# A change to a kernel

A Trainium2 kernel in Tile. Each change is traced through the code before it is run; then its result is given, and at the end why.

## The inputs

From the reference program:

~~~python
D_MODEL = 1024
BATCH = 1
SEQ = 1024
DEPTH = 1
DEC_BATCH = 8
DEC_SEQ = 8
PAST_LEN = 4096
PAGE_SIZE = 128
HEAD_DIM = 64
ATTN_W = D_MODEL // 2
CONV_W = D_MODEL // 4
POOL_W = D_MODEL - ATTN_W - CONV_W
MIX_W = ATTN_W + CONV_W + POOL_W
N_Q_HEADS = ATTN_W // HEAD_DIM
N_KV_HEADS = 2
Q_PER_KV = N_Q_HEADS // N_KV_HEADS
KV_W = N_KV_HEADS * HEAD_DIM
N_BRANCH = 3
CONV_HEADS = CONV_W // HEAD_DIM
CONV_K = 3
CONV_BUF = CONV_K - 1
POOL_WINDOWS = (2, 4, 8, 16)
POOL_GROUPS = len(POOL_WINDOWS)
POOL_GW = POOL_W // POOL_GROUPS
POOL_BUF = max(POOL_WINDOWS) - 1
CMP_BLOCK = 32
CMP_STRIDE = 16
SLC_BLOCK = 64
N_SLC = 16
WINDOW = 512
SLC_QBLOCK = 64
WIN_QBLOCK = 128
FFN_HIDDEN = -(-(8 * D_MODEL) // (3 * 256)) * 256
IN_WIDTHS = (ATTN_W,) + (KV_W,) * 6 + (N_Q_HEADS * N_BRANCH,) + (CONV_W,) * 3 + (POOL_W,)
IN_W = sum(IN_WIDTHS)
IN_SPLITS = tuple(np.cumsum(IN_WIDTHS)[:-1].tolist())
EPS = 1e-6
NEG = -1e30
FORCE = 1e4
ATTN_SCALE = HEAD_DIM ** -0.5
~~~

The reference program's inputs, by name, type and shape:

~~~text
x_prompt: float32 [1, 1024, 1024]
x_sample: float32 [8, 8, 1024]
cache_nsa_kv: float32 [1, 320, 128, 4, 2, 64]
state_win_kv: float32 [1, 8, 512, 2, 2, 64]
state_conv: float32 [1, 8, 2, 256]
state_pool: float32 [1, 8, 15, 256]
page_table: int32 [8, 32]
c_prompt: float32 [1, 1024]
c_sample: float32 [8, 1024]
norm_mix: float32 [1, 1024]
norm_ffn: float32 [1, 1024]
w_ada: float32 [1, 1024, 6144]
b_ada: float32 [1, 6144]
w_in: float32 [1, 1024, 2328]
w_out: float32 [1, 1024, 1024]
q_norm: float32 [1, 64]
k_norm: float32 [1, 3, 64]
cmp_pe: float32 [1, 2, 32, 64]
cmp_w1: float32 [1, 2, 2048, 64]
cmp_w2: float32 [1, 2, 64, 64]
conv_w: float32 [1, 3, 256]
conv_bias: float32 [1, 256]
pool_w: float32 [1, 4, 64, 64]
pool_scale: float32 [1, 256]
w_up: float32 [1, 1024, 5632]
w_down: float32 [1, 2816, 1024]
~~~

## The kernel

This version passes the check below. Parts that the changes do not touch are left out, as marked.

~~~python
from contextlib import ExitStack
import concourse.bass as bass
import concourse.tile as tile
from concourse import mybir
from concourse._compat import with_exitstack
F32 = mybir.dt.float32
F32R = mybir.dt.float32r
BF16 = mybir.dt.bfloat16
I32 = mybir.dt.int32
AF = mybir.ActivationFunctionType
OP = mybir.AluOpType
AX = mybir.AxisListType
PSUM = bass.MemoryType.PSUM
DRAM = bass.MemoryType.DRAM
P = 128
D = 1024
KT = D // P
SEQ = 1024
NB = 8
NT = 8
NS = NB * NT
T = SEQ + NS
CHUNKS = [(0, 384), (384, 384), (768, 320)]
HALF = 272
QUARTERS = [(HALF * c, HALF) for c in range(4)]
PRODUCTS = (4, 5, 2, 1, 3, 7, 6)
DOWN = ((1, 2), (3, 4), (5, 6), (7, 8), (9,), (0, 10))
# ... lines 28 to 34 left out
NPOOL = 320
# ... lines 36 to 40 left out
EARLY = 3
PACE = 0.5
EPS = 1e-6
ORDER = ["q0", "q1", "q2", "q3", "ks", "kw", "kc", "vc", "cg0", "ch0", "bg0", "cg1", "ch1", "bg1", "p0", "p1"]
# ... lines 45 to 55 left out
class Kernel:
# ... lines 57 to 62 left out
    def use(self, eng, cost, ready=0.0, table=None):
        if table is not None and table != self.table:
            self.table = table
            cost += 1.3
        self.t[eng] = max(self.t[eng], ready) + cost
        return self.t[eng]
    def spawn(self, prio, gen):
        self.tasks.append([prio if callable(prio) else lambda: prio, 0.0, gen])
# ... lines 71 to 83 left out
    def hold(self, test):
        n = 0
        while not test():
            n += 1
            assert n < 100000
            yield self.t["pe"] + 0.25
# ... lines 90 to 95 left out
    def give(self, tag, t):
        self.free[tag].append(t)
    def bank_of(self, tag):
        while not self.free[tag] or min(self.free[tag]) > self.t["pe"]:
            yield self.ready(tag)
        return self.take(tag)
# ... lines 102 to 123 left out
    def mm3(self, out, a, b, start, stop, chain=False):
        self.mm(out, a[0], b[0], start, False, chain)
        self.mm(out, a[0], b[1], False, False, chain)
        return self.mm(out, a[1], b[0], False, stop, chain)
# ... lines 128 to 134 left out
    def combine(self, out, a, b, op, n, ready=0.0, eng=None):
        cost = {"dve": 0.06 + n * 0.00107, "pool": 0.06 + n * 0.0023}
        if eng is None:
            eng = min(cost, key=lambda e: max(self.t[e], ready) + cost[e])
        (self.nc.vector if eng == "dve" else self.nc.gpsimd).tensor_tensor(out, a, b, op=op)
        return self.use(eng, cost[eng], ready) + 0.1
    def split(self, hi, lo, src, n, ready=0.0, eng="dve"):
# ... lines 142 to 153 left out
    def pool(self, name, side="right", **kw):
        return self.tc.tile_pool(name=name, bufs=1, side=side, reuse_waits="tile", **kw)
    def constants(self):
# ... lines 157 to 159 left out
        self.dram = self.ctx.enter_context(self.tc.tile_pool(name="dram", bufs=1, space=DRAM))
        def load(name, shape, dt=F32):
            t = c.tile(shape, dt, name="c_" + name)
            nc.gpsimd.dma_start(t, i[name])
            return t
        self.pt = c.tile([1, NB * PAGES], I32, name="pt")
        nc.sync.dma_start(self.pt, i["ptab"])
        self.load = load
# ... lines 168 to 183 left out
    def constants2(self):
        nc, c, load = self.nc, self.c, self.load
# ... lines 186 to 194 left out
        self.mod = c.tile([P, 6, KT, 9], F32, name="mod")
# ... lines 196 to 232 left out
    def constants3(self, c):
        nc = self.nc
        with self.pool("ctmp") as tp:
# ... lines 236 to 274 left out
            hi = tp.tile([P, 8], F32, name="hi")
# ... lines 276 to 288 left out
    def ada_rounds(self, pool, rs, bufs, eng, tag, margin=0.0):
        nc = self.nc
        steps = [(r, kq) for r in rs for kq in range(4)]
        W = {}
        def load(i):
            if i < len(steps):
                r, kq = steps[i]
                W[i] = []
                for g in range(4):
                    t = pool.tile([P, 2, 256], F32, name="wada", bufs=bufs)
                    self.ada_load = eng.dma_start(t, self.i["wada"][r * 4 + g, :, kq * 2:kq * 2 + 2, :])
                    W[i].append(t)
                W[i].append(self.use("dma", 2.9, self.t["pe"]) + 2.5)
            self.ada_loaded = i + 1
# ... lines 303 to 337 left out
    def square_sum(self, pool, ss, x, k, n, ready, width=384, eng="dve"):
        nc = self.nc
        sq = ss if k == 0 else pool.tile([P, width], F32, name="n_t", bufs=3)
        nc.scalar.activation(sq[:, :n], x, AF.Square)
        r = self.use("act", 0.09 + n * 0.00084, ready, table="silu")
        if k:
            r = self.combine(ss[:, :n], ss[:, :n], sq[:, :n], OP.add, n, r, eng)
        return r + 0.1
    def norm_load(self, c, x):
        c0, n = CHUNKS[c]
        self.x_load = self.nc.sync.dma_start(x, self.i["xT"][:, :, c0:c0 + n])
        return x, self.use("dma", n * 4096 / 380e3, self.t["pe"]) + 2.0
    def norm_scale(self, pool, c, rs, x, r, tag="b"):
# ... lines 351 to 354 left out
        if c == 2:
            ss = pool.tile([P, 384], F32, name="n_ss")
# ... lines 357 to 422 left out
        acc = yield from self.bank_of("b")
# ... lines 424 to 491 left out
        src = uv.rearrange("p v (n g c) -> p v g n c", g=2, c=8)
# ... lines 493 to 503 left out
    def compress_prompt(self, pool):
        nc = self.nc
        yield from self.hold(lambda: self.cmp_done == EARLY)
        raw = self.stream_tile()
        dst = raw.rearrange("p n (v k g c) -> p v g n k c", v=2, k=KT, g=2)
        src = self.kcv[:, :, 0:SEQ].rearrange("p v (n c k q) -> p v q n k c", n=8, c=8, k=KT)
# ... lines 510 to 578 left out
    def weights(self, pool, srcs, bufs=2, raw_bufs=2, lo_eng="dve"):
        nc = self.nc
        st = {"l": 0, "s": 0, "g": 0, "raw": {}, "hl": {}}
        def load():
            i = st["l"]
            if i < len(srcs):
                t = pool.tile([P, D], F32, name="w_raw", bufs=raw_bufs)
                nc.sync.dma_start(t, srcs[i])
                st["raw"][i] = (t, self.use("dma", 1.45, self.t["pe"]) + 2.0)
                st["l"] += 1
        def split():
            i = st["s"]
            if i < len(srcs):
# ... lines 592 to 594 left out
                hi = pool.tile([P, D], F32R, name="w_hi", bufs=bufs)
                lo = pool.tile([P, D], F32R, name="w_lo", bufs=bufs)
# ... lines 597 to 608 left out
        acc = self.bank()
# ... lines 610 to 613 left out
    def token_loads(self):
        for half in range(2):
            raw = self.stream_tile().rearrange("p a b -> p (a b)")[:, 0:1120].rearrange("p (k m) -> p k m", k=4)
            self.nc.sync.dma_start(raw, self.i["wtok"][:, half * 4:half * 4 + 4])
            self.wt_raw.append((raw, self.use("dma", 1.5, self.t["pe"]) + 2.0))
    def token_part(self, pool, h):
        nc = self.nc
        hi = pool.tile([P, KT, 280], F32R, name="wt_hi")
        lo = pool.tile([P, KT, 280], F32R, name="wt_lo")
        yield from self.hold(lambda: self.wt_raw)
        for half, (raw, at) in enumerate(self.wt_raw):
# ... lines 625 to 647 left out
    def head_norm(self, pool, out, acc, n, gain, tag="b", done=None):
# ... lines 649 to 665 left out
    def conv_steps(self, pool, j):
# ... lines 667 to 696 left out
        def bg(ch, acc):
# ... lines 698 to 700 left out
            nc.gpsimd.dma_start(self.mix_d[:, 4 + j, c0:c0 + n], ys[ch][:, :n])
        return cg, ch_, bg
    def pooling_steps(self, pool, j):
# ... lines 704 to 710 left out
        E = L + NB * 23
# ... lines 712 to 715 left out
        def step(ch, acc):
            c0, n = CHUNKS[ch]
            np_ = min(n, SEQ - c0)
            nc.scalar.activation(e[:, 15 + c0:15 + c0 + np_], acc[:, :np_], AF.Copy)
            if np_ < n:
                nc.scalar.activation(es[:, :, 15:], acc[:, np_:n].rearrange("p (b t) -> p b t", t=NT), AF.Copy)
            r = self.use("act", 0.3 + n * 0.00083, self.t["pe"])
            if ch == 2:
                self.spawn(0, finish(r))
        def finish(r):
# ... lines 726 to 742 left out
            for g, sg in enumerate((s, s2)):
# ... lines 744 to 747 left out
                nc.vector.tensor_tensor(f[r_], f[r_], e[r_, 15:31], op=OP.subtract)
                nc.vector.scalar_tensor_tensor(e[r_, 15:], sg[r_, 15:], iw, e[r_, 15:], op0=OP.mult, op1=OP.subtract)
                nc.vector.tensor_copy(e[r_, 15:31], f[r_])
            yield self.use("dve", 4.0) + 0.3
            for c0, n in CHUNKS:
# ... lines 753 to 757 left out
                y = pool.tile([P, 384], F32, name="py")
                nc.scalar.activation(y[:, :n], m[:, :n], AF.Copy, scale=self.poolsc[:, j:j + 1])
                self.use("act", 0.22 + n * 0.001, self.t["pe"])
                nc.scalar.dma_start(self.mix_d[:, 6 + j, c0:c0 + n], y[:, :n])
            self.pooled += 1
        return step
    def input_projection(self, h):
        nc = self.nc
        yield from self.hold(lambda: self.ada_loaded >= 8)
        zp_ = self.pool("zout", "left")
        zp = zp_.__enter__()
        self.vt = zp.tile([P, 9, 256], F32, name="vt_")
        self.gates = zp.tile([P, 9, 24], F32, name="gates")
        self.vcp = zp.tile([64, P], F32, name="vcp")
# ... lines 772 to 778 stand in the diff
        self.ada_pool = self.ada2.__enter__()
        with self.pool("z", "left") as z, self.pool("hn") as hn:
            load, split, get = self.weights(z, [self.i["win"][ORDER.index(n)] for n in order], raw_bufs=2, bufs=2)
            def tiles(names, step):
                for nm in names:
                    w = get()
                    load()
# ... lines 786 to 794 left out
            def qk(nm, ch, acc, c0, n):
# ... lines 796 to 801 left out
                self.spawn(0, self.head_norm(hn, out, acc, n, gain, done=done))
            load()
            load()
            split()
            self.spawn(0.5, self.late_ada())
            with self.pool("pre") as pp:
                self.spawn(0.6, self.up_weights_ahead(pp, 0))
                yield from tiles(["kc", "vc"], kcv)
                yield from self.hold(lambda: self.formed == 1)
            nc.gpsimd.dma_start(self.o["kcvcT"], self.kcv)
            z0 = self.z_steps
            self.spawn(lambda: 0.9 if self.octets <= PACE * (self.z_steps - z0) else 1.5, self.compress_more())
# ... lines 814 to 818 left out
            with self.pool("pooling") as pl:
                self.pooled = 0
                for j, names in ((0, ["ks"]), (1, ["kw"])):
# ... lines 822 to 824 left out
                    yield from self.hold(lambda: self.pooled > j)
            with self.pool("pre") as pp:
                self.spawn(0.6, self.up_weights_ahead(pp, 1))
                yield from tiles(["q0", "q1", "q2", "q3"], qk)
                yield from self.hold(lambda: self.formed == 2)
            yield from self.hold(lambda: self.prompt_at and self.heads == 18 and 5 in self.ada_at)
        self.ada2.__exit__(None, None, None)
    def up_weights_ahead(self, pool, j):
        nc = self.nc
        raw = pool.tile([P, 2, D], F32, name="p_raw")
        for x in range(2):
            nc.sync.dma_start(raw[:, x], self.i["wup"][j, x])
        at = self.use("dma", 2.9, self.t["pe"]) + 2.0
        src = self.up_operands(raw[:, 0], raw[:, 1])
        last = None
        for y, x in enumerate(PRODUCTS):
# ... lines 841 to 843 left out
            if len(src[x]) == 3:
                v = t[:, 1].bitcast(F32)
                at = self.combine(v, *src[x], 512, at, "pool")
# ... lines 847 to 863 left out
    def prompt_attention(self, pool):
        units = [(j, half, br) for j in range(8) for half in range(2) for br in ("slc", "win")]
        self.acc = None
        yield self.stacks_at
        for u, (j, half, br) in enumerate(units):
            if half == 0 and br == "slc":
                if j:
                    self.query_parts(self.query_pool, j)
            yield from self.hold(lambda: self.v_done >= u - 1)
# ... lines 873 to 878 stand in the diff
        nc, qs = self.nc, self.qs
        nc_ = 8 * j + 7
        ns = (j + 1) * P
        w0 = max(0, j - 4) * P
        nw = ns - w0
        zc = self.m_cmp[:, 56 - 8 * j:56 - 8 * j + nc_]
        if br == "slc":
            kj, off = 0, (0 if j < 7 else 64)
            seg = [(1, 64 - off, ns)] + ([(0, 0, nc_)] if j < 7 else [])
            lo, hi, mask, m0 = off, 64 + ns, self.m_slc, SEQ - ns - 64
        else:
            kj, off = 1, 64 + w0
            seg = [(2, 0, nw)] + ([(0, nw, nc_)] if j == 7 else [])
            lo, hi = 64 + w0, 64 + ns
            mask, m0 = (self.m_edge, -64 - w0) if j >= 4 else (self.m_slc, SEQ - ns - 64)
        cut = [lo, hi] if hi - lo <= 512 else [lo, lo + (hi - lo + 127) // 128 * 64, hi]
# ... lines 895 to 905 left out
        Pt = pool.tile([P, 4, SEQ], F32, name="P", bufs=2)
        ready = 0.0
        K = self.K[kj]
        for hl in range(2):
# ... lines 910 to 912 left out
            for x, (pieces, parts) in enumerate(banks):
                S = []
                for g in range(2):
                    S.append((yield from self.bank_of("S")))
                def score(g, a, p0, n, z):
                    s = slice(64 * g, 64 * g + 64)
                    return self.mm(S[g][:, p0:p0 + n], qs[z == 2][s, r], K[z == 1][s, a:a + n], z == 0, z == 2)
                self.together([lambda v=(g, *piece, z): score(*v) for piece in pieces for z in range(3) for g in (1, 0)])
                for g in range(2):
                    t[g] = self.t["pe"] + 0.1
                    for (y, col, p0, n, mk) in parts:
                        z = x if y == 0 else 0
                        nc.vector.tensor_tensor_reduce(out=Pt[:, 2 * g + hl, col:col + n], in0=S[g][:, p0:p0 + n], in1=mk,
# ... lines 926 to 928 left out
                    self.give("S", t[g])
# ... lines 930 to 949 left out
        self.spawn(0, self.values(pool, u, j, half, br, Pt, seg, ready + 0.1))
    def values(self, pool, u, j, half, br, Pt, seg, ready):
# ... lines 952 to 963 left out
        yield from self.hold(lambda: self.v_done == u)
        if br == "slc":
            self.acc = yield from self.bank_of("a")
# ... lines 967 to 1010 left out
        self.v_done = u + 1
# ... lines 1012 to 1025 left out
    def sample_select(self, pool, p, st):
# ... lines 1027 to 1038 left out
        S = yield from self.bank_of("S")
# ... lines 1040 to 1134 left out
    def sample_attention(self, pool):
# ... lines 1136 to 1143 left out
        for u in range(36):
            p, x = divmod(u, 9)
            st = sts[p]
            if x == 0 and p < 3:
                if p > 0:
                    yield from self.hold(lambda: self.combined >= p)
                self.spawn(1, self.sample_select(pool, p + 1, sts[p + 1]))
            yield from self.hold(lambda: "at" in st and u in self.loads and self.u_done >= u - 1)
            kv, at, src = self.loads.pop(u)
            yield max(at, st["at"])
            S = yield from self.bank_of("S")
            for b2 in range(2):
                self.mm(S[self.rows(b2), 0:512], self.qb[:, 2 * p + b2], kv[:, b2, :, 0:P], True, True)
# ... lines 1157 to 1159 left out
            if x < 8:
                i1 = st["bias"][:, 8 * x:8 * x + 8][:, :, None].to_broadcast([P, 8, 64])
                nc.vector.tensor_tensor_reduce(out=v(e), in0=v(S[:, 0:512]), in1=i1, scale=-1.0, scalar=3e38,
                                               op0=OP.add, op1=OP.min, accum_out=st["nm"][:, nx:nx + 1])
            else:
                nc.vector.tensor_tensor_reduce(out=e, in0=S[:, 0:512], in1=self.m_win, scale=-1.0, scalar=3e38,
                                               op0=OP.add, op1=OP.min, accum_out=st["nm"][:, nx:nx + 1])
            t = self.use("dve", 0.63, self.t["pe"] + 0.1)
            self.give("S", t)
# ... lines 1169 to 1171 left out
            self.spawn(2, self.sample_values(pool, u, st, kv, e, nx, t + 0.2, src))
            yield 0.0
    def sample_values(self, pool, u, st, kv, e, nx, ready, src):
        yield ready
        tr = yield from self.bank_of("S")
# ... lines 1177 to 1180 left out
        self.give("S", r)
        yield r
        o = yield from self.bank_of("a")
# ... lines 1184 to 1187 left out
        self.give("a", self.evac(st["part"][:, nx], o[:, 0:P], P))
# ... lines 1189 to 1191 left out
        if u % 9 == 8:
            yield from self.hold(lambda: self.u_done >= u + 1)
            yield from self.sample_combine(pool, st, u // 9)
    def sample_combine(self, pool, st, p):
# ... lines 1196 to 1198 left out
        ds_ = pool.tile([P, 4], F32, name="cs", bufs=2)
# ... lines 1200 to 1217 left out
        tr = yield from self.bank_of("S")
# ... lines 1219 to 1225 left out
        self.give("S", self.use("dve", 0.4, self.t["pe"]))
        nc.sync.dma_start(self.mix_d[:, 0:4, SEQ + 16 * p:SEQ + 16 * p + 16],
                            mo.rearrange("p r b t -> p r (b t)"))
        self.combined = p + 1
    def attention(self, ap, kp_, opened):
        self.masks(ap)
        self.use("dve", 1.0)
        yield from self.key_stacks()
        self.query_parts(ap, 0)
        with self.tc.issue_after(self.last_scale.ins):
            self.constants3(ap)
# ... lines 1237 to 1242 stand in the diff
        share = lambda: 1.9 + 0.4 * (self.cmp_done - EARLY) / (NB - EARLY)
        self.spawn(share, self.compress(cp, batches, 0))
# ... lines 1245 to 1250 stand in the diff
        nc.vector.scalar_tensor_tensor(out[:, :np_], acc[:, :np_], gate[:, m, 0:1], x[:, :np_], op0=OP.mult, op1=OP.add)
        if np_ < n:
            r = lambda a: a[:, np_:n].rearrange("p (b t) -> p b t", t=NT)
            tmp = pool.tile([P, NB, NT], F32, name="r_t", bufs=2)
            nc.vector.tensor_tensor(tmp, r(acc), gate[:, m, 1:9][:, :, None].to_broadcast([P, NB, NT]), op=OP.mult)
            nc.vector.tensor_tensor(r(out), r(x), tmp, op=OP.add)
        return self.use("dve", 0.13 + np_ * 0.00104 + (0.27 if np_ < n else 0), self.t["pe"] + 0.1)
    def halves(self, a):
        return a.rearrange("p (k m) -> p k m", m=P)
    def piece(self, pool, src, ready, eng="dve", names=("w_hi", "w_lo"), bufs=9):
        hi = pool.tile([P, 512], F32R, name=names[0], bufs=bufs)
        lo = pool.tile([P, 512], F32R, name=names[1], bufs=bufs)
        v = (lambda a: a) if len(src.shape) == 2 else self.halves
        r = self.split(v(hi), v(lo), src, 512, ready, eng)
        return hi, lo, r
    def weight_load(self, pool, src):
        t = pool.tile([P, D], F32, name="w_raw", bufs=3)
        self.nc.sync.dma_start(t, src)
# ... lines 1269 to 1276 stand in the diff
            if todo:
                raw.append(self.weight_load(wp, self.i["wout"][todo.pop(0)]))
        def split():
# ... lines 1280 to 1291 stand in the diff
                c, k0, t, at = mx.pop(0)
                for k in range(2):
                    hi = pool.tile([P, HALF], F32R, name="mh", bufs=17)
                    lo = pool.tile([P, HALF], F32R, name="ml", bufs=17)
                    r = self.split(hi, lo, t[:, k], HALF, at)
                    parts[c, k0 + k] = (hi, lo, r)
                fetch()
        fetch()
        load()
        for _ in range(3):
            fetch()
        load()
        split()
        mix(4)
        load()
        xq = [(c, k) for c in range(4) for k in range(4)]
        def x_load(n=2):
            for c, k in xq[:n]:
                dst, src = x1["load"](c, k)
# ... lines 1311 to 1316 stand in the diff
                w = ws.pop(0)
                load()
                for c in cs:
                    yield max(w[0][2], parts[c, 0][2])
                    acc = self.bank()
                    for k in range(KT):
                        wk = [self.halves(a)[:, k % 4] for a in w[k // 4][:2]]
                        self.mm3(acc[:, :HALF], wk, parts[c, k][:2], k == 0, k == KT - 1)
                    if c == cs[-1]:
                        split()
                    xv = x1["at"](c, m)
                    r = self.residual(xv, acc[:, :HALF], m, c * HALF, HALF, self.mod[:, 2], xv, nt)
                    nc.sync.dma_start(self.x1_d[:, m, c * HALF:c * HALF + HALF], xv)
# ... lines 1330 to 1337 stand in the diff
        nc = self.nc
        c0, n = QUARTERS[ch]
        np_ = min(n, SEQ - c0)
        yield ready
        yield from self.hold(lambda: ch < 2 or self.products >= 3 * (ch - 2) + 1)
        m = yield from self.bank_of("b")
        self.mm(m[:, :n], self.mean_d, ss, True, True)
        rs = nt.tile([P, HALF], F32, name="n_rs")
        nc.scalar.activation(rs, m[:, :n], AF.Sqrt, bias=self.eps[:, 0:1])
        r = self.use("act", 0.4, self.t["pe"], table="sqrt")
        self.give("b", r)
        nc.vector.reciprocal(rs, rs)
        yield self.use("dve", n * 0.0066 + 0.1, r) - 0.5
        s, sh = self.s2, self.mod[:, 3]
        for x in range(KT):
            k = x // 2 + x % 2 * 4
            t = x1["at"](ch, k)
            nc.vector.tensor_tensor(t, t, rs, op=OP.mult)
            r = self.use("dve", n * 0.00107 + 0.06)
            if np_ < n:
                v = t[:, np_:n].rearrange("p (b t) -> p b t", t=NT)
                nc.vector.tensor_tensor(v, v, s[:, k, 1:9][:, :, None].to_broadcast([P, NB, NT]), op=OP.mult)
                nc.vector.tensor_tensor(v, v, sh[:, k, 1:9][:, :, None].to_broadcast([P, NB, NT]), op=OP.add)
                r = self.use("dve", 0.3)
            nc.scalar.activation(t[:, :np_], t[:, :np_], AF.Identity, scale=s[:, k, 0:1], bias=sh[:, k, 0:1])
            self.h2_at[ch, k] = self.use("act", 0.22 + n * 0.001, r)
            if x % 2:
                yield self.t["dve"] - 1.0
        self.n2_done += 1
    def operands(self, pool, nt, p, i, x1, H):
        if p:
            hi, lo = [pool.tile([P, 7, HALF], F32R, name=f"b_{x}{i}") for x in ("hi", "lo")]
            hi, lo = [[a[:, y] for y in range(7)] for a in (hi, lo)]
        else:
            if i == 0:
                self.first = [[pool.tile([P, 4, HALF], F32R, name=f"b_{x}{y}") for x in ("hi", "lo")] for y in range(7)]
            hi, lo = [[self.first[y][x][:, i] for y in range(7)] for x in range(2)]
        at = [self.h2_at[2 * p + c, i + 4 * h] for h in range(2) for c in range(2)]
        yield max(at) - 1.0
        B = {(h, c): x1["at"](2 * p + c, i + 4 * h) for h in range(2) for c in range(2)}
        B11, B12, B21, B22 = B[0, 0], B[0, 1], B[1, 0], B[1, 1]
        src = {4: (B21, B11, OP.subtract), 5: (B22,), 2: (B11,), 1: (B11, B22, OP.add), 3: (B12, B22, OP.subtract),
               7: (B21, B22, OP.add), 6: (B11, B12, OP.add)}
        H[p, i] = (hi, lo)
        for y, x in enumerate(PRODUCTS):
            t, r = src[x][0], max(at)
            if len(src[x]) == 3:
                t = nt.tile([P, HALF], F32, name="b_t", bufs=3)
                r = self.combine(t, *src[x], HALF, r)
            self.op_at[p] = self.split(hi[y], lo[y], t, HALF, r)
# ... lines 1388 to 1390 left out
    def up_operands(self, ra, rb):
        A11, A12 = ra[:, 0:512], ra[:, 512:1024]
        A21, A22 = rb[:, 0:512], rb[:, 512:1024]
        return {4: (A22,), 5: (A11, A12, OP.add), 2: (A21, A22, OP.add), 1: (A11, A22, OP.add), 3: (A11,),
                7: (A12, A22, OP.subtract), 6: (A21, A11, OP.subtract)}
    def unit_weights(self, wp, n, raw, out):
        nc = self.nc
        while n not in raw:
            yield 0.0
        if isinstance(raw[n], int):
            for y in range(7):
                parts = [wp.tile([P, 512], F32R, name=nm, bufs=9) for nm in ("w_hi", "w_lo")]
                for x in range(2):
                    nc.sync.dma_start(parts[x].bitcast(F32), self.w_d[raw[n], :, y, x])
                out.append((*parts, self.use("dma", 1.45, self.t["pe"]) + 2.0))
                yield
            return
        (ra, ta), (rb, tb) = raw[n]
        src = self.up_operands(ra, rb)
        for x in PRODUCTS:
            t, r = src[x][0], max(ta, tb)
            if len(src[x]) == 3:
                t = wp.tile([P, 512], F32, name="w_s", bufs=2)
                r = self.combine(t, *src[x], 512, r)
            out.append(self.piece(wp, t, r))
# ... lines 1416 to 1468 left out
    def down_operands(self, pool, j, p, g, r):
# ... lines 1470 to 1474 left out
        T = {}
        def form(x, a, b):
            u, v = {5: ("A", 0), 6: ("A", 1), 7: ("C", 0), 4: ("C", 1)}[x]
            if v == 0:
                T[u] = pool.tile([P, 2, HALF], F32, name="f_T", bufs=2)
# ... lines 1480 to 1504 left out
    def ffn(self, wp, fp, H, state, ahead):
# ... lines 1506 to 1512 left out
        raw = {}
        def load(n):
            if n < len(runs):
                j = runs[n][0]
                raw[n] = j if j < AHEAD_W else tuple(self.weight_load(wp, self.i["wup"][j, x]) for x in range(2))
        load(0)
        W = []
# ... lines 1520 to 1524 left out
        for n, (j, ps) in enumerate(runs):
# ... lines 1526 to 1549 left out
            W = nxt
            if n == NH // 2:
                self.tc.keep_in_program_order(self.nc.sync.dma_start(self.o["winKV"], self.i["swinKV"]))
    def down_weights(self, group, h, pool, names, bufs, out):
        nc = self.nc
        src = self.i["wdown"].rearrange("(k z) p d -> z p k d", z=2)
        ks, q = group
        R, at = [], 0.0
# ... lines 1558 to 1567 left out
        def combine(t, a, b, op, r):
            if t is None:
                t = view(self.wts.tile([P, 512], F32, name="w_s", bufs=2))
            return t, self.combine(t, a, b, op, n, r, "pool")
        s1, r1 = combine(None, A21, A22, OP.add, at)
        s2, r2 = combine(None, s1, A11, OP.subtract, r1)
        for x in (1, 2, 6, 5, 4, 7, 3):
            t, r = {1: (A11, at), 2: (A12, at), 4: (A22, at), 6: (s2, r2)}.get(x, None) or ((s1, r1) if x == 5 else (s3, r3) if x == 7 else (s2, r2))
            hi = pool().tile([P, 512], F32R, name=names[0], bufs=bufs)
            lo = pool().tile([P, 512], F32R, name=names[1], bufs=bufs)
# ... lines 1578 to 1584 left out
    def down_tokens(self, pool, steps, out):
        raw, todo = [], [v for v in steps if v[2] == len(DOWN) - 1]
        def load(n):
            for ks, q, e, p, x in todo[:n]:
                t = self.dp.tile([P, 2, HALF], F32, name="g_raw", bufs=3)
                self.nc.sync.dma_start(t[:, p:], self.g_r[:, p, STORED[x], p:])
                raw.append((t, self.use("dma", 0.75 - 0.37 * p, self.t["pe"]) + 2.0))
            del todo[:n]
# ... lines 1593 to 1621 left out
    def down_plan(self):
        groups = [(slice(g[0], g[-1] + 1, max(1, g[-1] - g[0])), len(g)) for g in DOWN]
# ... lines 1624 to 1639 left out
    def down_step(self, d, v):
        groups, W, G, plan, tok = d
# ... lines 1642 to 1652 left out
    def down_run(self, d, dp):
        nc = self.nc
        groups, W, G, plan, tok = d
# ... lines 1656 to 1662 left out
        def x1_load():
            for h, c in x1q[:2]:
                n = min(HALF, SEQ - c * HALF)
                self.x_first = nc.sync.dma_start(x2[c][:, 4 * h:4 * h + 4, :n],
                                                 self.x1_d[:, 4 * h:4 * h + 4, c * HALF:c * HALF + n])
# ... lines 1668 to 1670 left out
        last = len(groups) - 1
        def done(m, c):
            t = x2[c][:, m]
            if c == 3:
                v = t[:, n3:].rearrange("p (b t) -> p b t", t=NT)
                nc.vector.tensor_tensor(v, v, self.mod[:, 5, m, 1:9][:, :, None].to_broadcast([P, NB, NT]), op=OP.mult)
# ... lines 1677 to 1679 left out
        for e, (_, q) in enumerate(groups):
            for h in range(2):
                for p in range(2):
                    bank, part = {}, {}
                    if e == 1 and h == p == 0:
                        with self.tc.issue_after(self.last_share.ins):
                            nc.scalar.dma_start(xs, self.x1_d[:, :, SEQ:])
                    for x in DOWN_PRODUCTS:
                        for i in range(2):
# ... lines 1689 to 1694 left out
                            for z in range(q):
                                s = slice(256 * z + P * i, 256 * z + P * i + P)
                                self.mm3(acc, (w[0][:, s], w[1][:, s]), (g[0][:, z], g[1][:, z]), new and z == 0,
                                         z == q - 1, not new)
                            ma, mb, c0, c1 = 4 * h + i, 4 * h + 2 + i, 2 * p, 2 * p + 1
                            add = lambda m, c, v: self.combine(x2[c][:, m], x2[c][:, m], v[0], OP.add, HALF, v[1], "pool")
# ... lines 1701 to 1722 left out
                            while plan and plan[0][0] <= slot:
                                with self.tc.issue_after(self.last_share.ins) if slot < 42 else ExitStack():
                                    self.down_step(d, plan.pop(0)[1])
                            yield 0.0
    def tail(self):
# ... lines 1728 to 1734 left out
        wp = self.wts = wt_.__enter__()
        p0_ = self.pool("p0")
        p0 = p0_.__enter__()
        nt_ = self.pool("nt")
        nt = nt_.__enter__()
        xb_ = [self.pool(f"x1b{i}") for i in range(4)]
        xb = {}
        for i in reversed(range(4)):
            pool = xb_[i].__enter__()
            xb[i] = pool.tile([P, 2, 2, HALF], F32, name="x1b")
        xa_ = self.pool("x1a")
        xa = xa_.__enter__()
        xa = [xa.tile([P, KT, HALF], F32, name=f"x1a{c}") for c in range(2)]
# ... lines 1748 to 1754 stand in the diff
            yield from self.hold(lambda: self.n2_done >= 2)
            for i in range(4):
                yield from self.operands(p0, nt, 0, i, x1, H)
            xa_.__exit__(None, None, None)
            state["p0"] = True
        self.spawn(0.5, first_pair())
        with self.pool("out", "left") as op:
            yield from self.output_projection(wp, op, nt, x1, None)
        f_ = self.pool("ffn", "left")
        fp = f_.__enter__()
        p1_ = []
        def second_pair():
            yield from self.hold(lambda: self.n2_done >= 4 and state["p0"])
            for i in range(4):
                p1_.append(self.pool(f"p1{i}", "left"))
                pool = p1_[-1].__enter__()
                yield from self.operands(pool, nt, 1, i, x1, H)
# ... lines 1772 to 1774 left out
            self.gs = p1_[-1].__enter__()
            state["p1"] = True
        self.spawn(0.5, second_pair())
        d = self.down_plan()
        self.d_w = {}
        opened = []
        def close():
            p0_.__exit__(None, None, None)
            opened.append(self.pool("down_g"))
            self.d_tok = self.down_tokens(opened[0].__enter__(), d[4], d[2])
        state["close"] = close
        def down_first():
            plan = d[3]
            while plan and plan[0][0] <= 0:
# ... lines 1789 to 1791 left out
                self.down_step(d, plan.pop(n)[1])
# ... lines 1793 to 1802 left out
        opened[0].__exit__(None, None, None)
        wt_.__exit__(None, None, None)
    def front(self, h):
# ... lines 1806 to 1808 left out
        def begin(pool, c, x):
            rs = pool.tile([P, 384], F32, name="n_rs", bufs=2)
            xs[c] = self.norm_load(c, x())
            self.spawn(0.4 + 0.1 * c, self.norm_scale(pool, c, rs, *xs[c]))
            self.spawn(0.4 + 0.1 * c, self.modulate(c, xs[c][0], h[c][0], h[c][1], self.h_at[c]))
        with self.pool("norm") as np_:
            with self.pool("ada") as ap:
# ... lines 1816 to 1819 left out
                x1 = self.kv.rearrange("p v t -> p (v t)")[:, 0:KT * CHUNKS[1][1]]
                with self.tc.issue_after(self.ada_load.ins):
                    begin(np_, 1, lambda: x1.rearrange("p (k t) -> p k t", k=KT))
# ... lines 1823 to 1826 left out
            with self.pool("norm2") as n2:
                with self.tc.issue_after(self.ada_load.ins):
                    begin(n2, 2, lambda: n2.tile([P, KT, CHUNKS[2][1]], F32, name="x2"))
                self.x_loaded = True
                yield from self.hold(lambda: len(self.h_done) == 3)
    def build(self):
        nc = self.nc
        self.ada_at = {}
        self.h_at = [[0.0] * KT for _ in CHUNKS]
# ... lines 1836 to 1842 stand in the diff
        self.octets = self.z_steps = 0
        self.h_done = set()
        self.cmp_done = self.heads = self.v_done = self.u_done = 0
        self.ada_done = self.x_loaded = False
        self.ada_loaded = 0
        self.wt_raw = []
        self.tok_last = None
        self.constants()
        st_ = self.pool("stream", "left")
        self.stream = st_.__enter__()
        cp_ = self.pool("cmp", "left")
        self.cp = cp = cp_.__enter__()
        kp_ = self.pool("kv")
        kp = kp_.__enter__()
        self.kv = kp.tile([P, 4, T], F32, name="kv_")
        self.ksw, self.kcv = self.kv[:, 0:2], self.kv[:, 2:4]
        self.kcp = kp.tile([P, 64], F32, name="kcp")
        hp_ = self.pool("h")
        hp = hp_.__enter__()
# ... lines 1862 to 1867 stand in the diff
        self.post_free = True
        self.constants2()
        self.pool_counts()
        early = lambda: 0.9 if self.octets * 30 < EARLY * 4 * self.z_steps else 2
        self.run((1, self.front(h)), (1, self.input_projection(h)), (early, self.compress(cp, range(EARLY), 1)))
        hp_.__exit__(None, None, None)
        self.psum_phase("ps_s", {"S": 6, "a": 2})
        self.cmp_tags = ("S", "a")
        with self.pool("att", "left") as ap:
            self.K = [[ap.tile([P, 64 + SEQ], F32R, name=f"k{x}{j}") for x in "hl"] for j in range(2)]
            with ExitStack() as opened:
                self.run((0, self.attention(ap, kp_, opened)), (3, self.sample(opened, cp, range(EARLY, NB))))
        for p in self.zout:
            p.__exit__(None, None, None)
# ... lines 1882 to 1888 stand in the diff
        self.gs = None
        self.forming = []
        self.stores = []
        self.steps = 0
        self.run((1, self.tail()))
        self.ps_ctx.__exit__(None, None, None)
# ... lines 1895 to 1897 left out
def layout(inp):
# ... lines 1899 to 1904 left out
    x = np.concatenate([f["x_prompt"][0], f["x_sample"].reshape(NS, D)], 0)
    d["xT"] = feat(x.T)
    cc = np.concatenate([f["c_prompt"], f["c_sample"], np.zeros((23, D), np.float32)], 0)
    d["cT"] = feat(cc.T)
# ... lines 1909 to 1913 left out
    d["kgain"] = c(np.tile(f["k_norm"][0], (1, 2)).T)
# ... lines 1915 to 1925 left out
    d["win"] = c(np.stack([feat(t).reshape(P, D) for t in tiles]))
# ... lines 1927 to 1930 left out
    d["wout"] = c(wo.reshape(KT, P, KT, P).transpose(2, 1, 0, 3)).reshape(KT, P, D)
    d["wup"] = c(f["w_up"][0].reshape(KT, P, 2, NH, P).transpose(3, 2, 1, 0, 4)).reshape(NH, 2, P, D)
    d["wdown"] = c(f["w_down"][0].reshape(NH, P, D))
# ... lines 1934 to 1937 left out
    for kv in range(2):
        order = (0, 1) if kv == 0 else (1, 0)
        u.append(np.concatenate([w1[kv, o].transpose(1, 2, 0, 3).reshape(P, 8, 64) for o in order], -1))
# ... lines 1941 to 1945 left out
    d["convb"] = c(f["conv_bias"][0].reshape(2, P).T)
    d["poolw"] = c(f["pool_w"][0])
    d["poolsc"] = c(f["pool_scale"][0].reshape(2, P).T)
    pool = f["cache_nsa_kv"][0]
    raw = pool[:, :, 0:2].reshape(NPOOL, 8, 8, 2, 2, 2, 64)
    raw = raw.transpose(0, 3, 6, 4, 2, 5, 1).reshape(NPOOL, P, 256)
    d["cacheA"] = c(raw)
# ... lines 1953 to 1956 left out
    kT = sw[:, :, 0].reshape(NB, 4, P, P).transpose(0, 3, 1, 2)
    vv = sw[:, :, 1].reshape(NB, 4, P, P).transpose(0, 2, 1, 3)
    d["swinKV"] = c(np.concatenate([kT, vv], 3))
    d["sconvT"] = c(f["state_conv"][0].reshape(NB, 2, 2, P).transpose(3, 2, 0, 1))
    d["spoolT"] = c(f["state_pool"][0].reshape(NB, 15, 2, P).transpose(3, 2, 0, 1))
    d["ptab"] = c(f["page_table"].reshape(1, NB * PAGES))
    return d
def unlayout(r):
    import numpy as np
    c = np.ascontiguousarray
    y = r["yT"].transpose(2, 1, 0).reshape(T, D)
# ... lines 1968 to 1970 left out
    kv = np.stack([kcvc[:, 0], kcvc[:, 1], kskw[:, 0], vt[:, :P]], 1).reshape(T, 4, 2, 64)
    win = np.stack([kskw[:, 1], vt[:, P:]], 1).reshape(T, 2, 2, 64)
    kv_ = r["winKV"]
    old = np.stack([kv_[..., :P].transpose(0, 2, 3, 1), kv_[..., P:].transpose(0, 2, 1, 3)], 3)
    old = old.reshape(NB, 512, 2, 2, 64)[:, NT:]
    ws = np.concatenate([old, win[SEQ:].reshape(NB, NT, 2, 2, 64)], 1)
    conv_s = r["convS"].transpose(2, 3, 1, 0).reshape(NB, 2, 256)
# ... lines 1978 to 2006 left out
~~~

## The check

Each version is built for the chip and then run in the instruction-level simulator with its race detector on. The run must end, and the outputs must be finite and agree with the reference within bounds. A version can fail by a data race, a semaphore race, a deadlock, NaN or inf, wrong values, a read of memory that it has not written, or a refusal by the build. The simulator fills memory that was never written with NaN and refuses most reads of bytes that still belong to an earlier tile. Tile gives a tile its slot at its first write; tiles of one tag take their slots in the order in which the code first writes them, while other ready work may be reordered; a deadlock over slots is found when the kernel is built.

## Change 1, to the kernel above

~~~diff
--- before.py
+++ after.py
@@ -772,7 +772,8 @@
         with self.pool("tok", "left") as tp:
             yield from self.token_part(tp, h)
         zq_ = self.pool("zq", "left")
-        self.q = zq_.__enter__().tile([P, 4, T], F32, name="q")
+        self.q_pool = zq_.__enter__()
+        self.q = self.q_pool.tile([P, 4, T], F32, name="q", tag="q", bufs=1)
         self.zout = (zq_, zp_)
         order = ["kc", "vc", "cg0", "ch0", "bg0", "cg1", "ch1", "bg1", "p0", "ks", "p1", "kw", "q0", "q1", "q2", "q3"]
         self.ada2 = self.pool("ada2", "left")
@@ -873,6 +874,7 @@
             yield from self.scores(pool, u, j, half, br)
     def query_parts(self, pool, j):
         self.query_pool = pool
+        self.q_parts = j + 1
         self.qs = [pool.tile([P, 4, P], F32R, name=x, bufs=2) for x in ("qh", "ql")]
         self.split(*self.qs, self.q[:, :, j * P:(j + 1) * P], 512)
     def scores(self, pool, u, j, half, br):
@@ -1237,6 +1239,8 @@
             self.sample_setup(ap)
         self.use("dve", 5.0)
         kp_.__exit__(None, None, None)
+        ep = opened.enter_context(self.pool("early"))
+        self.spawn(3.5, self.first_projection(ep))
         pp = opened.enter_context(self.pool("prompt"))
         self.spawn(lambda: 1.8 + self.v_done / 32, self.prompt_attention(pp))
     def sample(self, opened, cp, batches):
@@ -1245,6 +1249,46 @@
         sp = opened.enter_context(self.pool("samp", "left"))
         yield self.t["dve"]
         self.spawn(lambda: 2 + 1.1 * self.u_done / 36, self.sample_attention(sp))
+    def first_projection(self, pool):
+        nc = self.nc
+        yield from self.hold(lambda: self.q_parts == NB and self.v_done >= 12)
+        mix = self.q_pool.tile([P, KT, 2, HALF], F32R, name="mix0", tag="q", bufs=1)
+        for k in range(0, KT, 4):
+            nc.sync.dma_start(mix[:, k:k + 4, 1].bitcast(F32), self.mix_d[:, k:k + 4, 0:HALF])
+        at = self.use("dma", 3.0, self.t["pe"]) + 2.5
+        raw = {}
+        def load(m):
+            if m < KT:
+                t = pool.tile([P, D], F32, name="e_raw")
+                nc.sync.dma_start(t, self.i["wout"][m])
+                raw[m] = (t, self.use("dma", 1.45, self.t["pe"]) + 2.5)
+        load(0)
+        yield at
+        for k in range(KT):
+            hi, lo = mix[:, k, 0], mix[:, k, 1]
+            src = lo.bitcast(F32)
+            nc.scalar.activation(hi, src, AF.Copy)
+            r = self.use("act", 0.09 + HALF * 0.00084, at)
+            at = self.combine(lo, src, hi.bitcast(F32), OP.subtract, HALF, r, "dve")
+            if k % 2:
+                yield at
+        for m in range(KT):
+            t, r = raw.pop(m)
+            yield r
+            ws = [self.piece(pool, self.halves(t[:, x * 512:x * 512 + 512]), r, names=("e_hi", "e_lo"), bufs=2)
+                  for x in range(2)]
+            load(m + 1)
+            xr = pool.tile([P, HALF], F32, name="e_x")
+            nc.sync.dma_start(xr, self.i["xT"][:, m, 0:HALF])
+            yield max(ws[1][2], at)
+            acc = yield from self.bank_of("S")
+            for k in range(KT):
+                w = [self.halves(a)[:, k % 4] for a in ws[k // 4][:2]]
+                self.mm3(acc[:, :HALF], w, (mix[:, k, 0], mix[:, k, 1]), k == 0, k == KT - 1)
+                if k % 2:
+                    yield 0.0
+            self.give("S", self.residual(xr, acc[:, :HALF], m, 0, HALF, self.mod[:, 2], xr, pool))
+            nc.sync.dma_start(self.x1_d[:, m, 0:HALF], xr)
     def residual(self, out, acc, m, c0, n, gate, x, pool):
         nc = self.nc
         np_ = min(n, SEQ - c0)
@@ -1269,8 +1313,8 @@
         return t, self.use("dma", 1.45, self.t["pe"]) + 2.0
     def output_projection(self, wp, pool, nt, x1, opened):
         nc = self.nc
-        groups = ((0,), (1,), (2, 3))
-        MIX = {(0, 0): 1, (0, 1): 1, (0, 2): 1, (0, 3): 1, (1, 0): 1, (1, 1): 1, (1, 2): 1, (1, 3): 1, (1, 7): 4}
+        groups = ((1,), (2, 3))
+        MIX = {(1, 0): 1, (1, 1): 1, (1, 2): 1, (1, 3): 1, (1, 7): 4}
         todo = [m for _ in groups for m in range(KT)]
         raw, ws, mx, parts = [], [], [], {}
         def load():
@@ -1280,12 +1324,12 @@
             if raw:
                 t, at = raw.pop(0)
                 ws.append([self.piece(wp, self.halves(t[:, x * 512:x * 512 + 512]), at, None) for x in range(2)])
-        order = [(c, k) for c in range(4) for k in range(0, KT, 2)]
+        order = [(c, k) for c in range(1, 4) for k in range(0, KT, 2)]
         def fetch():
             if order:
                 c, k = order.pop(0)
                 t = pool.tile([P, 2, HALF], F32, name="mixc", bufs=4)
-                (nc.sync if c == 0 else nc.scalar).dma_start(t, self.mix_d[:, k:k + 2, c * HALF:c * HALF + HALF])
+                (nc.sync if c == 1 else nc.scalar).dma_start(t, self.mix_d[:, k:k + 2, c * HALF:c * HALF + HALF])
                 mx.append((c, k, t, self.use("dma", 0.8, self.t["pe"]) + 2.2))
         def mix(n=1):
             for _ in range(n):
@@ -1311,6 +1355,15 @@
                 nc.scalar.dma_start(dst, src)
             del xq[:n]
         x_load()
+        def first_norm():
+            ss = nt.tile([P, HALF], F32, name="n_ss", bufs=2)
+            for k in range(KT):
+                while len(xq) > 14 - k // 2:
+                    yield self.t["pe"] + 0.25
+                r = self.square_sum(nt, ss, x1["at"](0, k), k, HALF, self.t["pe"], HALF, None)
+                yield r
+            self.spawn(0, self.late_norm(nt, 0, x1, ss, r + 1.0))
+        self.spawn(0, first_norm())
         for cs in groups:
             ss = {c: nt.tile([P, HALF], F32, name="n_ss", bufs=2) for c in cs}
             for m in range(KT):
@@ -1330,8 +1383,7 @@
                     r = self.square_sum(nt, ss[c], xv, m, HALF, r, HALF, None)
                     if m == KT - 1:
                         self.spawn(0, self.late_norm(nt, c, x1, ss[c], r + 1.0))
-                if m % 2 == 0:
-                    x_load()
+                x_load(2 if m % 2 == 0 or cs[0] == 1 else 0)
                 if mx and (cs[0], m) in MIX:
                     mix(MIX[cs[0], m])
     def late_norm(self, nt, ch, x1, ss, ready):
@@ -1748,7 +1800,8 @@
         xT = self.i["xT"].rearrange("p (h i) t -> p h i t", i=4)
         def x_load(c, i):
             if c < 2:
-                return xa[c][:, 2 * i:2 * i + 2], self.i["xT"][:, 2 * i:2 * i + 2, c * HALF:c * HALF + HALF]
+                src = self.i["xT"] if c else self.x1_d
+                return xa[c][:, 2 * i:2 * i + 2], src[:, 2 * i:2 * i + 2, c * HALF:c * HALF + HALF]
             return xb[i][:, c - 2], xT[:, :, i, c * HALF:c * HALF + HALF]
         x1 = {"load": x_load, "at": lambda c, k: xa[c][:, k] if c < 2 else xb[k % 4][:, c - 2, k // 4]}
         def first_pair():
@@ -1836,7 +1889,7 @@
         self.s_free = [0.0, 0.0]
         self.stacks_at = self.prompt_at = None
         self.combined = 0
-        self.n2_done = 0
+        self.n2_done = self.q_parts = 0
         self.psum_phase("ps_a", {"S": 2, "b": 6})
         self.cmp_tags = ("b", "b")
         self.raw = {}
@@ -1862,6 +1915,7 @@
         h = [(hp.tile([P, KT, n], F32R, name=f"h_hi{c}"), hp.tile([P, KT, n], F32R, name=f"h_lo{c}"))
              for c, (_, n) in enumerate(CHUNKS)]
         self.mix_d = self.dram.tile([P, 8, T], F32, name="mix_d")
+        self.x1_d = self.dram.tile([P, KT, T], F32, name="x1_d")
         self.w_d = self.dram.tile([AHEAD_W, P, 7, 2, 512], F32, name="w_d")
         self.formed = 0
         self.w1 = None
@@ -1882,7 +1936,6 @@
         cp_.__exit__(None, None, None)
         st_.__exit__(None, None, None)
         self.psum_phase("ps_f", {"b": 8})
-        self.x1_d = self.dram.tile([P, KT, T], F32, name="x1_d")
         self.g_d = self.dram.tile([P, 2, 7, NH // 2, 2, HALF], F32, name="g_d")
         self.g_r = self.dram.tile([P, 2, 7, 2, HALF], F32, name="g_r")
         self.hidden = {}
~~~

### Trace

1. Hunks in order.
- 772: `q` takes tag "q", bufs=1, and its pool is kept as `self.q_pool`.
- 873: `query_parts` records `q_parts = j + 1`.
- 1237: right-side pool "early" opens and `first_projection` is spawned at priority 3.5.
- 1245: `first_projection` is added. It uses mix0 (tag "q"), e_raw, e_hi, e_lo, e_x, one "S" bank at a time, and stores to x1_d columns 0:272. It also reads `mix_d`, `wout`, `xT`.
- 1269 and 1280: chunk 0 leaves `groups`, `MIX` and `order`, and the sync queue now fetches chunk 1.
- 1311: `first_norm` is added for chunk 0.
- 1330: the `x_load` pacing changes.
- 1748: chunk 0 of xa is loaded from x1_d.
- 1836, 1862, 1882: `q_parts` is initialised and x1_d is created earlier.

2. Does mix0 fit the q slot? q is 4*1088*4 = 17408 bytes; mix0 is 8*2*272*4 = 17408 bytes. They are equal, so the shared slot does not grow.

3. Can mix0 take the slot while q is still to be read? The hold asks for `self.q_parts == NB`. `query_parts` sets that to 8 at j=7 and calls `self.split` with no yield between, so the last printed read of q is traced before the task can resume. `sample_setup(ap)` runs before the spawn, and the sample scores read `self.qb`. Bodies that are left out might read q, which the printed lines do not show.

4. Is mix_d[:, :, 0:272] complete? Columns 0 to 271 need query blocks j = 0, 1, 2, which are units 0 to 11. `query_parts(7)` is called at u=28, after the u=27 trip passed `v_done >= 26`, so `v_done >= 12` is already met. The attention store itself lies in left-out lines. Rows 4 to 7 are stored during the input projection. Tile tracks the DRAM tile's read after write.

5. The operand split. DMA writes `mix[:, k:k+4, 1]`, shapes [128,4,272] on both sides. ACT writes hi from lo's bits, then `combine(lo, src, hi.bitcast(F32), OP.subtract, ...)` replaces lo exactly in place, with one element per position. All operands lie in SBUF and F32R outputs come from compute engines. Both halves of each k are written before any matmul reads them.

6. The eight trips of m. At m=0, `load(0)` fills raw[0], two pieces are made (e_hi and e_lo, bufs=2, both filled), then `load(1)` reuses e_raw after the pieces read it. At m=3 the pieces wait for the m=2 matmuls, which are traced earlier. At m=7, `load(8)` does nothing. e_x is rewritten only after the previous x1_d store has read it. No wait points forward.

7. PSUM. `acc[:, :HALF]` is 272 fp32 = 1088 bytes, inside one bank. The group starts at k=0 and stays open across `yield 0.0`, but the bank has been taken from "S" and no other group shares it, so another group's first matmul, which clears bits by bank and quadrant as the Trainium skill's PSUM page says, does not reach it. `give` follows the residual's read.

8. Space: the early pool adds 4096 + 4*2048 + 1088 = 13376 bytes where kv released 17408 + 256. The full total at that phase cannot be formed from printed lines.

9. The projection's mix counts. `order` now has 3*4 = 12 entries. `mix(4)` takes chunk 1, MIX (1,0) to (1,3) take chunk 2, and (1,7) takes chunk 3: 12 in all. At most 16 mh tiles live in 17 slots, and chunk 1's are free at m=7. `todo` holds 16 weights for two groups of eight. These counts agree.

10. Is the x operand of the first group loaded in time? The list is unchanged: `xq = [(c, k) for c in range(4) for k in range(4)]`, so (1,0) stands at index 4. The single `x_load()` before the loop has n=2 and loads (0,0) and (0,1), which is xa[0] channels 0 to 3.

11. Run the first trips with `groups = ((1,), (2, 3))`.
- m=0, c=1: `xv = x1["at"](1, 0)` is `xa[1][:, 0]`. `self.residual(xv, acc..., xv, nt)` reads it as `x` and writes it as `out`. Only afterwards does `x_load(2 ...)` load (0,2), (0,3).
- m=1: the residual touches `xa[1][:, 1]`, still unloaded. Then (1,0), (1,1) are loaded, covering channels 0 to 3 and overwriting two residual results.
- m=2: the channel is loaded by now, and (1,2), (1,3) follow.
- m=7: all of chunk 1 has long been loaded.

In the version before, group (0,) came first with (0,0) loaded, and by its end ten entries had been taken, so (1,0) preceded chunk 1. Removing chunk 0's group removed those trips.

12. Could another line write xa[1] earlier? Its tiles are made in `tail` as `x1a0` and `x1a1`, separate names. The only loader is `x_load` inside `output_projection`. `first_norm` only reads chunk 0 and calls no load. `late_norm(nt, 1, ...)` is spawned after m=7. So the m=0 `scalar_tensor_tensor` is the first access of x1a1: its write gives the tile its slot, and its input has never been written under that name. Tile cannot order a read behind a DMA traced later, except as a write after the read.

13. Remaining places. `first_norm` waits for `len(xq) <= 14 - k // 2`: at k=0 that is 14, true after the first load; at k=4 it is 12, true after m=0's load; at k=6 it is 11, with (0,3) loaded. Chunk 0 itself is covered. x1_d columns 0:272 are stored before the tail reads them, and the tile now exists before `first_projection`. Group (2,3) finds its entries loaded.

14. Weighing. The x1a1 read at c=1, m=0 happens on every schedule, because trace order fixes it. The bytes are either stale from earlier tiles or NaN fill; the read check meets them before any output value is compared. The doubled residual overwrite would give wrong values later, but it ranks second. The space of the early pool is the only unsettled risk ahead of it. The forecast is a failure by reading a tile that has not been written.

Verdict before the run: it reads memory that it has not written, or goes out of bounds (chance of passing: 4 in 100).

### Result

The version read memory that it had not written, or went out of bounds.

~~~text
RuntimeError: Attempt to read data for sbuf tensor x1a1_10892 (id: 885) accessed memory that's potentially conflicting with
  - unit_10170 (line 1124, id: 816)
~~~

## Trying a fix

Steps 10 to 12 found it. The refused tile `x1a1_10892` (id 885) is `xa[1]`, read by the residual before entry (1, 0) is loaded. `unit_10170` (id 816, left-out line 1124) still owned those bytes. Loading six entries before the loop supplies (1, 0) and (1, 1).

~~~diff
--- before.py
+++ after.py
@@ -1355,5 +1355,5 @@
                 nc.scalar.dma_start(dst, src)
             del xq[:n]
-        x_load()
+        x_load(6)
         def first_norm():
             ss = nt.tile([P, HALF], F32, name="n_ss", bufs=2)
~~~

Six entries cover chunk 0 and channels 0 to 3 of chunk 1; the call after m=0 brings channels 4 to 7 before m=4. Ten entries then remain and are gone after m=4, before group (2, 3). `first_norm` sees `len(xq)` at 10, below its strictest limit 11. No tile is added. A race that the first fault hid remains the risk, so a pass is likely but not sure. Chance of passing: 82 in 100.

The patched version passed the check.

The run confirms that loading (1, 0) and (1, 1) before the loop cures the fault; no second one showed, though the patched version was not run on a chip. `first_projection` stays, and the chunk 0 group stays dropped. The ten entries named before the run are those left ahead of the loop; after m=0 eight are left. What is given up is pacing: four more entries are issued ahead of the loop. With ten left, `while len(xq) > 14 - k // 2` no longer waits and could be removed.

## Why change 1 failed

The rule: by the check's own terms most reads of bytes that still belong to an earlier tile are refused, and in Tile a load traced later cannot feed an earlier read. Before the change, ten entries had been taken by the end of group (0,), two ahead of the loop and eight in it, chunk 1's four among them. By the code a chip would be harmed (not run): `x1_d` would get stale-based channels 0 and 1, and the late load would overwrite those residuals in `xa[1]`.

The trace in hindsight. Steps 10 to 12 decided it and hold against the message. The first run settles the space doubt of step 8: the kernel built and reached the simulator. Steps 3 and 4 leaned on left-out lines for other reads of `q` and for the attention store into `mix_d`; the patched version, which keeps those parts, passed. Step 14 was therefore wrong to call the space of the early pool the only unsettled risk ahead of the fault: steps 3 and 4 had left two more open. The overwrite that step 14 ranked second is gone too, since the patched version loads (1, 0) before m=0.

To carry over. When a change drops or reorders the groups of a loop that also paces a prefetch list, recount the list's order against the trips, the first ones above all: the part of a tile that a trip reads must have its load issued earlier in the code.
